# A change to a kernel

A Trainium2 kernel in raw Bass. Each change is traced through the code before it is run; then its result is given, and at the end why.

## The inputs

From the reference program:

~~~python
D_MODEL = 1024
BATCH = 1
SEQ = 512
DEPTH = 1
CONV_WIDTH = D_MODEL
CONV_K = 3
HEAD_DIM = 64
N_Q_HEADS = 8
N_KV_HEADS = 2
GQA_GROUP = N_Q_HEADS // N_KV_HEADS
WINDOW = 128
BLOCK = WINDOW
ROPE_THETA = 10000.0
Q_WIDTH = N_Q_HEADS * HEAD_DIM
KV_WIDTH = N_KV_HEADS * HEAD_DIM
D_FF = 2816
FFN_CONV_K = 3
EPS = 1e-5
IN_SIZES = (CONV_WIDTH, CONV_WIDTH, CONV_WIDTH, Q_WIDTH, KV_WIDTH, KV_WIDTH, D_MODEL, D_MODEL)
IN_WIDTH = sum(IN_SIZES)
IN_SPLITS = tuple(int(c) for c in np.cumsum(IN_SIZES)[:-1])
N_SB_HEADS = 8
N_FOX_HEADS = 8
SB_WIDTH = N_SB_HEADS * HEAD_DIM
FOX_WIDTH = N_FOX_HEADS * HEAD_DIM
MIX_WIDTH = SB_WIDTH + FOX_WIDTH
IN_WIDTH_2 = 3 * SB_WIDTH + 3 * FOX_WIDTH + N_FOX_HEADS
BLOCK_Q = 128
N_MOD = 9
EPS_2 = 1e-6
_drawn_inputs = setup_inputs
def setup_inputs(seed=0):
    out = dict(first_inputs(seed))
    for name, value in second_inputs(seed + 1).items():
        if name != "x":
            out[name + "_2"] = value
    return out
def setup_inputs(seed=0):
    import zlib
    import numpy as np
    out = dict(_drawn_inputs(seed))
    spreads = {}
    factors = {'b_attn_out': 4.341,
     'sinks': 5.548,
     'norm_ffn_w': 3.777,
     'ffn_conv_b': 5.4,
     'b_mod_2': 3.639,
     'g_ffn1_2': 6.342,
     'g_mix_2': 4.565,
     'g_q_2': 8.0,
     'g_k_2': 8.0,
     'g_ffn2_2': 7.942}
    for name, (base, spread) in spreads.items():
        noise = np.random.default_rng([zlib.crc32(name.encode()), seed]).standard_normal(out[name].shape)
        drawn = base * np.exp(spread * noise) if base else spread * noise
        out[name] = jnp.asarray(drawn.astype(out[name].dtype))
    for name, factor in factors.items():
        out[name] = (out[name] * factor).astype(out[name].dtype)
    return out
~~~

## The kernel

This version passes the check below. Parts that the changes do not touch are left out, as marked.

~~~python
from contextlib import ExitStack
import numpy as np
import concourse.bass as bass
from concourse import mybir
from concourse.alu_op_type import AluOpType as ALU
ACT = mybir.ActivationFunctionType
F32 = mybir.dt.float32
F32R = mybir.dt.float32r
I32 = mybir.dt.int32
AX_X = mybir.AxisListType.X
P = 128
SEQ = 512
TB = SEQ // P
D_MODEL = 1024
KC = D_MODEL // P
HEAD_DIM = 64
# ... lines 17 to 22 left out
N_FOX = 8
# ... lines 24 to 54 left out
W_N = 2 * P
# ... lines 56 to 75 left out
U = {}
def stage_units(name, strips):
    U[name] = len(UNITS)
# ... lines 79 to 85 left out
def ffn_units(name, a, a0, b, b0, down):
    t0 = 0
    for part, tiles in enumerate(FF_PARTS):
        stage_units((name, "up", part), [s for t in range(t0, t0 + tiles) for s in ((a, a0 + t * P, 0, KC), (b, b0 + t * P, 0, KC))])
# ... lines 90 to 98 left out
THIRD = [U[n] + 2 for n in ((0, "up", 0), (1, "up", 0), "gate_f", (2, "up", 0))]
MOD_AT = {}
for _u in range(U["mix_out"] + 2, U[0, "down", 2]):
    _m = sum(map(len, MOD_AT.values()))
    MOD_AT[_u] = list(range(_m, min(_m + (2 if 0 <= _u - U[0, "down", 0] < KC else 1), MOD_CHUNKS)))
# ... lines 104 to 109 stand in the diff
    for _p in range(3):
        Y_FILL[_f, _p] = 16 + _f * FF_TILES + sum(FF_PARTS[:_p])
def constants():
    c = np.zeros((P, N_CONST), np.float32)
    p, f = np.arange(P)[:, None], np.arange(P)[None, :]
    half = HEAD_DIM // 2
    c[:, C_IDENT:C_IDENT + P] = p == f
    c[:, C_ROT:C_ROT + P] = np.where(f % HEAD_DIM < half, -1.0 * (p == f + half), 1.0 * (p == f - half))
# ... lines 118 to 126 left out
    c[:, C_FREQ] = np.float32(ROPE_THETA) ** (-(2.0 * (np.arange(P) % half)).astype(np.float32) / HEAD_DIM)
# ... lines 128 to 134 left out
def f32(t):
    return t.bitcast(F32)
def two_blocks(nc, d, out):
    ctx = ExitStack()
    with ctx:
        def sb(name, shape, dt=F32, stack=ctx):
            return stack.enter_context(nc.sbuf_tensor(name, shape, dt))
        def sem(name):
            return ctx.enter_context(nc.semaphore(name))
# ... lines 144 to 167 left out
        rstd = sb("rstd", [P, SEQ])
# ... lines 169 to 171 left out
        t_a = [sb(f"t_a{n}", [P, SEQ + 2]) for n in range(2)]
        t_b = [sb(f"t_b{n}", [P, SEQ]) for n in range(2)]
        sb("align", [P, 32])
        u_hi = sb("u_hi", [P, KC, SEQ], F32R)
        u_lo = sb("u_lo", [P, KC, SEQ], F32R)
# ... lines 177 to 221 left out
        ps = ctx.enter_context(nc.psum_tensor("ps", [P, 8, SEQ], F32))
# ... lines 223 to 226 left out
        raw_in = [sem(f"raw_in{n}") for n in range(SLOTS)]
        hi_cut, lo_cut, unit_done = sem("hi_cut"), sem("lo_cut"), sem("unit_done")
        bank_read = [sem(f"bank_read{n}") for n in range(2)]
        first_in, const_in, pos_landed, row_landed = (sem(n) for n in ("first_in", "const_in", "pos_landed", "row_landed"))
        x_landed = [sem(f"x_landed{tb}") for tb in range(TB)]
        vec_landed = [sem(f"vec_landed{t}") for t in range(len(VEC_TILES))]
        x_turned, x_set, vec_turned, vec_set = (sem(n) for n in ("x_turned", "x_set", "vec_turned", "vec_set"))
        warm_set, row_root, row_scaled, half_turned, half_hi, half_lo = (
            sem(n) for n in ("warm_set", "row_root", "row_scaled", "half_turned", "half_hi", "half_lo"))
        pool_set, const_set, tables_set = sem("pool_set"), sem("const_set"), sem("tables_set")
        angle_set, silu_c_set = sem("angle_set"), sem("silu_c_set")
        act_own, dve_own, pe_own = sem("act_own"), sem("dve_own"), sem("pe_own")
# ... lines 239 to 244 stand in the diff
        hidden_pre = sem("hidden_pre")
        rotated, roped, v_turned, v_set, k_copied, kv_set = (
            sem(n) for n in ("rotated", "roped", "v_turned", "v_set", "k_copied", "kv_set"))
        q_hi_set, q_lo_set, v_hi_set, v_lo_set = (sem(n) for n in ("q_hi_set", "q_lo_set", "v_hi_set", "v_lo_set"))
        w_scored, w_peak, w_exped, w_prob, w_turned, w_valued, w_out = (
            sem(n) for n in ("w_scored", "w_peak", "w_exped", "w_prob", "w_turned", "w_valued", "w_out"))
        p_hi_set, p_lo_set = sem("p_hi_set"), sem("p_lo_set")
        o_hi_set, o_lo_set, gated, g_set, ga_set, at_set = (
            sem(n) for n in ("o_hi_set", "o_lo_set", "gated", "g_set", "ga_set", "at_set"))
        mod_in = [sem(f"mod_in{n}") for n in range(MOD_RING)]
        mod_taken, mod_turned, mod_summed, mod_set = (sem(n) for n in ("mod_taken", "mod_turned", "mod_summed", "mod_set"))
        f_set, f_turned, f_sum, f_log, f_exp, fc_summed, fc_set, fc_turned, nf_set, aux_set = (
            sem(n) for n in ("f_set", "f_turned", "f_sum", "f_log", "f_exp", "fc_summed", "fc_set", "fc_turned", "nf_set", "aux_set"))
        proj_v, pv_turned = sem("proj_v"), sem("pv_turned")
        st_q_hi, st_q_lo, st_v_hi = (sem(n) for n in ("st_q_hi", "st_q_lo", "st_v_hi"))
        at_scored, at_valued, at_out, p_cut, pt_hi = (sem(n) for n in ("at_scored", "at_valued", "at_out", "p_cut", "pt_hi"))
        sb_soft, sb_kept, sb_masked, sb_later, sb_exped = (sem(n) for n in ("sb_soft", "sb_kept", "sb_masked", "sb_later", "sb_exped"))
        head_sq, head_total, head_root, head_normed = (sem(n) for n in ("head_sq", "head_total", "head_root", "head_normed"))
        fx_peak, fx_exped, fx_prob, fx_turned = (sem(n) for n in ("fx_peak", "fx_exped", "fx_prob", "fx_turned"))
        out_turned, out_copied, out_written = sem("out_turned"), sem("out_copied"), sem("out_written")
# ... lines 265 to 279 left out
        plain_r = t_a[0][:, 2:2 + SEQ]
        v_t = t_a[0][:, 2:2 + SEQ]
        pos32 = t_a[1][:, 2:2 + SEQ]
        ang, rnd, cos_t, sin_t = att_a[:, 0:SEQ], att_a[:, SEQ:2 * SEQ], att_b[:, 0:SEQ], att_b[:, SEQ:2 * SEQ]
        w_mod = d["w_mod_2"][0]
        out_tok = out[0].rearrange("(t p) n -> p t n", p=P)
        GAIN = {"mix": lambda c: vcol("norm_mix_w", c), "ffn0": lambda c: vcol("norm_ffn_w", c)}
        SHIFT = {"mix": None, "ffn0": None}
        for _s, _name in enumerate(("ffn1", "mix2", "ffn2")):
# ... lines 289 to 294 stand in the diff
        def half(h):
            return slice(h * HALF, (h + 1) * HALF)
        def half_bank(h, c):
            return ps[:, 2 + (h * KC + c) % TURN_BANKS, 0:HALF]
        def win_pieces(n):
# ... lines 300 to 302 left out
        def load_vec(e, t):
            for name, n in VEC_TILES[t]:
                r = VEC[name] - t * P
                src = d[name]
                axes = "abcd"[:len(src.shape)]
                flat = src.rearrange(" ".join(axes) + " -> (" + " ".join(axes) + ")") if len(axes) > 1 else src
# ... lines 309 to 341 left out
        def scalar(e):
# ... lines 343 to 356 left out
            def root(which):
                for h in range(2):
                    e.wait_ge(total_done, 2 * SQ[which] + h + 1)
                    after_own(e.activation(rstd[:, half(h)], total_bank(h), ACT.Ln, bias=EPS_COL[EPS_OF[which]], scale=1.0 / D_MODEL))
                    e.activation(rstd[:, half(h)], rstd[:, half(h)], ACT.Exp, scale=-0.5).then_inc(rstd_set, 1)
            def norm(which, first_unit, groups=0):
                cut_hi(first_unit + 2)
                root(which)
                if groups:
                    e.wait_ge(mod_set, groups)
                if first_unit:
                    e.wait_ge(unit_done, first_unit)
                f = FILL[which]
                shift = SHIFT[which] or (lambda c: 0.0)
# ... lines 371 to 381 stand in the diff
                    cut_hi(u + 2)
                    if which and c >= 2:
                        e.wait_ge(summed, SQ[which] * N_SUM + c - 1)
                    if which and c < KC - 1:
                        e.wait_ge(bank_read[u % 2], u // 2 + 1)
                        e.activation(t_b[c % 2][:, :], x[:, c, :], ACT.Square).then_inc(squared, 1)
                    elif which:
                        e.preload_act_table_set(LN_EXP)
                        cut_hi(u + 3)
                        for h in range(2):
                            if h == 0:
                                e.wait_ge(x_half, SQ[which] + 1)
                            else:
                                e.wait_ge(bank_read[u % 2], u // 2 + 1)
                            e.activation(t_b[c % 2][:, half(h)], x[:, c, half(h)], ACT.Square).then_inc(squared, 1)
            load_vec(e, 0)
            e.dma_start(pos32.bitcast(I32), d["positions"].broadcast_to([P, SEQ])).then_inc(pos_landed, 16)
            def row_norm(tb):
# ... lines 400 to 403 left out
                after_own(e.activation(row_r[:, tb:tb + 1], ssq[:, tb:tb + 1], ACT.Ln, bias=EPS_COL[EPS1], scale=1.0 / D_MODEL))
                e.activation(row_r[:, tb:tb + 1], row_r[:, tb:tb + 1], ACT.Exp, scale=-0.5).then_inc(row_root, 1)
            def first_hi(h, c):
# ... lines 407 to 409 left out
                e.activation(u_hi[:, c, half(h)], half_bank(h, c), ACT.Copy, scale=GAIN["mix"](c)).then_inc(half_hi if h == 0 else u_hi_set, 1)
# ... lines 411 to 424 left out
            for n, c in enumerate(QKV):
# ... lines 426 to 430 left out
                dst = q1[:, c, :] if c < 4 else (k1[:, 0, :] if c == 4 else v_t)
                e.activation(dst, ubank(u), ACT.Identity, bias=vcol("b_in", IN1["q"] // P + c)).then_inc(bank_read[u % 2], 1)
# ... lines 433 to 451 left out
            def stage_values(v_src):
                for h in range(2):
                    cols = slice(HEAD_DIM * h, HEAD_DIM * (h + 1))
                    e.activation(v_hi[:, :, h, cols], v_src(h), ACT.Copy).then_inc(v_hi_set, 1)
            def win_exp(n, head):
# ... lines 457 to 461 left out
                e.activation(es, nm, ACT.Exp, bias=sink_c[:, head:head + 1]).then_inc(w_exped, 1)
# ... lines 463 to 468 left out
            for r in range(4):
                for j in range(2):
                    t = 2 * r + j
                    for s, sec in enumerate(("cc", "cx", "cb", "gc")):
# ... lines 473 to 491 left out
                        if sec == "cc":
# ... lines 493 to 496 left out
                            e.activation(t_b[j][:, :], ubank(u), ACT.Identity, bias=vcol("b_in", IN1["cc"] // P + t)).then_inc(bank_read[u % 2], 1)
                        elif sec == "cb":
                            e.wait_ge(bank_read[u % 2], u // 2 + 1)
                            e.activation(y_hi[:, t, :], t_b[j][:, :], ACT.Copy).then_inc(y_hi_set, 1)
                        elif sec == "gc":
                            e.wait_ge(unit_done, u + 1)
                            e.activation(g_conv[:, t, :], ubank(u), ACT.Sigmoid, bias=vcol("b_in", IN1["gc"] // P + t)).then_inc(bank_read[u % 2], 1)
# ... lines 504 to 510 left out
            for t in range(KC):
# ... lines 512 to 516 left out
                e.activation(t_b[t % 2][:, :], ubank(u), ACT.Sigmoid, bias=vcol("b_in", IN1["ga"] // P + t)).then_inc(bank_read[u % 2], 1)
                cut_hi(u + 3)
                e.wait_ge(hidden_set, t + 1)
                e.activation(y_hi[:, t, :], t_b[t % 2][:, :], ACT.Copy).then_inc(y_hi_set, 1)
            residual(U["mix_out"], "ffn0")
            def ffn(f, last=None):
                for part, tiles in enumerate(FF_PARTS):
                    u0 = U[f, "up", part]
                    y0 = Y_FILL[f, part]
                    for t in range(tiles):
# ... lines 527 to 532 left out
                        if f == 0:
                            e.activation(t_a[j][:, 2:2 + SEQ], ubank(u), ACT.Copy).then_inc(bank_read[u % 2], 1)
                            e.wait_ge(hidden_pre, KC + g + 1)
                            e.activation(t_b[j][:, :], t_b[j][:, :], ACT.Silu).then_inc(hidden_act, 1)
                        else:
                            if t < 2:
                                e.wait_ge(u_lo_set, (FILL[f"ffn{f}"] + 1) * KC)
                            e.activation(t_b[j][:, :], ubank(u), ACT.Silu).then_inc(bank_read[u % 2], 1)
                        cut_hi(u + 3)
                        e.wait_ge(bank_read[(u + 1) % 2], (u + 1) // 2 + 1)
                        e.activation(y_hi[:, t, :], t_b[j][:, :], ACT.Copy).then_inc(y_hi_set, 1)
                    if part < 2:
                        residual(U[f, "down", part])
                if last:
                    residual(U[f, "down", 2], last)
            norm("ffn0", U[0, "up", 0])
# ... lines 549 to 554 stand in the diff
            norm("mix2", U["gate_f"], 3)
            p0 = U["proj"]
            NF = TB * N_FOX
            fa, fe, fl = (gate[:, n * NF:(n + 1) * NF] for n in range(3))
            def stage_q(q_src, n0):
# ... lines 560 to 568 left out
            def stage_v(i):
                u = p0 + 3 * i + 2
                e.wait_ge(pv_turned, i + 1)
                for h in range(2):
                    cols = slice(HEAD_DIM * h, HEAD_DIM * (h + 1))
                    e.activation(v_hi[:, :, h, cols], ubank(u).rearrange("p (t n) -> p t n", n=P)[:, :, cols], ACT.Copy).then_inc(st_v_hi, 1)
            def sb_soft_plus(i, n):
# ... lines 576 to 581 left out
                e.activation(a[:, :], a[:, :], ACT.Ln, bias=1.0).then_inc(sb_soft, 1)
# ... lines 583 to 586 left out
            def fox_exp(i, n):
# ... lines 588 to 590 left out
                for b in range(TB):
                    j = TB - 1 - b
                    ins = e.activation(att[n][:, TRI_OFF[j]:TRI_OFF[j] + TRI_N[j]], tri(slot_banks(i, n), j), ACT.Exp,
                                       bias=nm[:, b:b + 1], accum_out=den[:, b:b + 1])
# ... lines 595 to 599 left out
            def square_q(t):
                e.wait_ge(head_normed, 2 * t)
                e.wait_ge(bank_read[(p0 + 3 * (N_SB + t)) % 2], (p0 + 3 * (N_SB + t)) // 2 + 1)
                e.activation(t_b[0][:, :], fq[:, :], ACT.Square).then_inc(head_sq, 1)
            def square_k(t):
                e.wait_ge(bank_read[(p0 + 3 * (N_SB + t) + 1) % 2], (p0 + 3 * (N_SB + t) + 1) // 2 + 1)
                e.activation(t_b[1][:, :], fk[:, :], ACT.Square).then_inc(head_sq, 1)
            def roots(i, t):
# ... lines 608 to 611 left out
                for c in range(2):
                    e.activation(t_b[c][:, :], t_b[c][:, :], ACT.Exp, scale=-0.5).then_inc(head_root, 1)
# ... lines 614 to 622 left out
            def fill_head(c):
                e.activation(u_hi[:, c, :], heads[:, c, :], ACT.Copy).then_inc(u_hi_set, 1)
# ... lines 625 to 627 left out
            e.wait_ge(u_lo_set, (FILL["mix2"] + 1) * KC)
            e.activation(t_b[0][:, :], ubank(u), ACT.Copy).then_inc(bank_read[u % 2], 1)
# ... lines 630 to 638 left out
            e.activation(fe, fe, ACT.Ln, bias=1.0).then_inc(f_log, 1)
# ... lines 640 to 674 left out
            for i in range(N_SB, N_STEPS):
# ... lines 676 to 685 left out
                if last:
# ... lines 687 to 689 left out
                    e.activation(u_hi[:, i, :], bank(slot_banks(i, 0)[0]), ACT.Copy).then_inc(u_hi_set, 1)
# ... lines 691 to 703 left out
                if i + 2 == N_STEPS:
                    e.activation(u_hi[:, i, :], bank(slot_banks(i, 0)[0]), ACT.Copy).then_inc(u_hi_set, 1)
# ... lines 706 to 711 left out
            residual(U["w_o"], "ffn2")
            norm("ffn2", U[2, "up", 0], 4)
            ffn(2)
            u0 = U[2, "down", 2]
            for c in range(KC + 1):
                if c < KC:
                    cut_hi(u0 + c + 2)
                if c:
                    dst = out_sb[:, c - 1, :]
                    e.wait_ge(out_turned, c)
                    e.activation(dst, bank(2 + (c - 1) % 4), ACT.Copy).then_inc(out_copied, 1)
        def vector(e):
# ... lines 724 to 729 left out
            def cut_lo(u):
# ... lines 731 to 736 left out
                e.tensor_tensor(w_lo[u % SLOTS][:, 0:n_k, :], w_raw[u % SLOTS][:, 0:n_k, :], f32(w_hi[u % SLOTS][:, 0:n_k, :]), ALU.subtract).then_inc(lo_cut, 1)
            def add_square(which, c):
                n = SQ[which] * N_SUM + c
                e.wait_ge(squared, SQ[which] * N_SQ + c + 1)
                if which == "ffn1":
                    if c == 0:
                        e.tensor_scalar(ssum_b[:, :], t_b[0][:, :], w2e[:, 0:1], None, ALU.mult).then_inc(summed_b, 1)
                    else:
                        e.wait_ge(summed_b, c)
                        e.scalar_tensor_tensor(out=ssum_b[:, :], in0=t_b[c % 2][:, :], scalar=w2e[:, c:c + 1], in1=ssum_b[:, :],
                                               op0=ALU.mult, op1=ALU.add).then_inc(summed_b, 1)
                if c == 0:
                    if SQ[which]:
                        e.wait_ge(total_done, 2 * SQ[which])
                    e.tensor_copy(ssum[:, :], t_b[0][:, :]).then_inc(summed, 1)
                else:
                    e.wait_ge(summed, n)
                    e.tensor_tensor(ssum[:, :], ssum[:, :], t_b[c % 2][:, :], ALU.add).then_inc(summed, 1)
            def norm(which, first_unit):
                f = FILL[which]
                n0 = SQ[which] * N_NORM
                def low(c, cols=slice(0, SEQ), ready=None):
                    if ready is None:
# ... lines 760 to 785 stand in the diff
                    u = u0 + c
                    cut_lo(u + 2)
                    e.wait_ge(unit_done, u + 1)
                    if u0 == U[1, "down", 0] and c == 0:
                        e.wait_ge(x_final, KC)
                    halves = [half(0), half(1)] if which and c == KC - 1 else [slice(0, SEQ)]
                    for cols in halves:
                        if gain is None:
                            ins = e.tensor_tensor(x[:, c, cols], x[:, c, cols], ubank(u)[:, cols], ALU.add)
                        else:
                            ins = e.scalar_tensor_tensor(out=x[:, c, cols], in0=ubank(u)[:, cols], scalar=gain(c), in1=x[:, c, cols], op0=ALU.mult, op1=ALU.add)
                        ins.then_inc(bank_read[u % 2] if cols is halves[-1] else x_half, 1)
                    if which == "ffn1" and 0 <= c - 2 < MOD_BANKS[0]:
                        mod_sum(0, c - 2)
                    if which and c < KC - 1:
                        add_square(which, c)
# ... lines 802 to 807 left out
            def mod_sum(g, k):
                t = MOD_GROUPS[g][0] + 4 * k
                e.wait_ge(mod_turned, sum(MOD_BANKS[:g]) + k + 1)
                e.tensor_reduce(mod[:, t:t + 4], bank(2 + k).rearrange("p (t n) -> p t n", n=P), AX_X, ALU.add).then_inc(mod_summed, 1)
            def mod_finish(g):
                t0, t1 = MOD_GROUPS[g]
                e.wait_ge(mod_summed, sum(MOD_BANKS[:g + 1]))
                after_own(e.tensor_tensor(mod[:, t0:t1], mod[:, t0:t1], vec[:, VEC["b_mod_2"] + t0:VEC["b_mod_2"] + t1], ALU.add))
                def mod_gain(s):
# ... lines 817 to 819 left out
                    ins = e.scalar_tensor_tensor(out=gain, in0=sc, scalar=1.0, in1=vec[:, g_col:g_col + KC], op0=ALU.add, op1=ALU.mult)
# ... lines 821 to 825 left out
                def mod_factor(s):
                    ga = mod[:, (3 * s + 2) * KC:(3 * s + 3) * KC]
                    return e.tensor_scalar(gains[:, (3 + s) * KC:(4 + s) * KC], ga, 1.0, 0.5 if s != 1 else 1.0, ALU.add, ALU.mult)
                if g == 0:
                    ins = mod_gain(0)
                elif g == 1:
                    ins = mod_factor(0)
                elif g == 2:
# ... lines 834 to 840 left out
            def mod_chunk(m):
# ... lines 842 to 846 left out
                else:
                    e.wait_ge(mod_taken, m)
                    e.scalar_tensor_tensor(out=acc, in0=r, scalar=c_act[:, k:k + 1], in1=acc, op0=ALU.mult, op1=ALU.add).then_inc(mod_taken, 1)
            def conv(dst, src, w_col, last_sem, bias=None):
# ... lines 851 to 855 left out
                e.scalar_tensor_tensor(out=dst, in0=src[:, 0:SEQ], scalar=w_col(0), in1=dst, op0=ALU.mult, op1=ALU.add).then_inc(last_sem, 1)
# ... lines 857 to 866 left out
            def first_lo(h, c):
                e.wait_ge(half_hi if h == 0 else u_hi_set, c + 1)
                e.scalar_tensor_tensor(out=u_lo[:, c, half(h)], in0=half_bank(h, c), scalar=GAIN["mix"](c), in1=f32(u_hi[:, c, half(h)]),
                                       op0=ALU.mult, op1=ALU.subtract).then_inc(half_lo if h == 0 else u_lo_set, 1)
# ... lines 871 to 908 left out
            def rope(n):
                dst = q1[:, n - 1, :] if n else k1[:, 0, :]
# ... lines 911 to 914 left out
                e.tensor_tensor(dst, t_b[0][:, :], t_b[1][:, :], ALU.add).then_inc(roped, 1)
# ... lines 916 to 921 left out
            def stage_heads(n, q_src, k_src, v_src):
                e.wait_ge(q_hi_set, 2 * n + 1)
                e.scalar_tensor_tensor(out=q_lo2, in0=q_src, scalar=SCALE, in1=f32(q_hi2), op0=ALU.mult, op1=ALU.subtract).then_inc(q_lo_set, 1)
                e.wait_ge(q_hi_set, 2 * n + 2)
                e.tensor_tensor(k_lo2, k_src, f32(k_hi2), ALU.subtract).then_inc(q_lo_set, 1)
                if v_src is not None:
                    stage_values(n, v_src)
            def stage_values(n, v_src):
                for h in range(2):
                    cols = slice(HEAD_DIM * h, HEAD_DIM * (h + 1))
                    e.wait_ge(v_hi_set, 2 * n + h + 1)
                    e.tensor_tensor(v_lo[:, :, h, cols], v_src(h), f32(v_hi[:, :, h, cols]), ALU.subtract).then_inc(v_lo_set, 1)
# ... lines 934 to 948 left out
            def cut_banks(pieces, n0):
                for i, (b, at, w) in enumerate(pieces):
                    e.wait_ge(p_hi_set, n0 + i + 1)
                    e.tensor_tensor(w_p_lo[:, at:at + w], ps[:, b, 0:w], f32(w_p_hi[:, at:at + w]), ALU.subtract).then_inc(p_lo_set, 1)
# ... lines 953 to 1013 left out
            def ffn(f, gain=None, last=None, final=False):
                for part, tiles in enumerate(FF_PARTS):
                    u0 = U[f, "up", part]
                    y0 = Y_FILL[f, part]
                    for t in range(tiles):
# ... lines 1019 to 1033 left out
                        e.tensor_tensor(y_lo[:, t, :], t_b[j][:, :], f32(y_hi[:, t, :]), ALU.subtract).then_inc(y_lo_set, 1)
# ... lines 1035 to 1070 left out
            def stage_v(i):
                u = p0 + 3 * i + 2
                e.wait_ge(st_v_hi, 2 * i + 2)
                for h in range(2):
                    cols = slice(HEAD_DIM * h, HEAD_DIM * (h + 1))
# ... lines 1076 to 1082 left out
            def sb_cut(n, ready, n0):
                first = own[0]
                for k in range(4):
                    if k < 3:
                        _, at, w = PACKED[k]
                        e.wait_ge(ready, n0 + k + 1)
                        e.tensor_copy(p_hi[n][:, at:at + w], att[n][:, at:at + w]).then_inc(dve_own, 1)
                        own[0] += 1
                    if k:
                        _, at, w = PACKED[k - 1]
                        e.wait_ge(dve_own, first + k)
                        e.tensor_tensor(p_lo[n][:, at:at + w], att[n][:, at:at + w], f32(p_hi[n][:, at:at + w]), ALU.subtract).then_inc(p_cut, 1)
            def fox_peak(i, n):
# ... lines 1096 to 1103 left out
                e.tensor_tensor(nm, forget, mx, ALU.subtract).then_inc(fx_peak, 1)
# ... lines 1105 to 1113 left out
            def fox_cut(i, n):
                for k, (b, at, w) in enumerate(packed(slot_banks(i, n))):
                    e.wait_ge(pt_hi, 6 * (i - N_SB) + 3 * n + k + 1)
                    e.tensor_tensor(p_lo[n][:, at:at + w], ps[:, b, 0:w], f32(p_hi[n][:, at:at + w]), ALU.subtract).then_inc(p_cut, 1)
# ... lines 1118 to 1130 left out
            def fill_head(pos):
                c = HEAD_ORDER[pos]
                e.wait_ge(u_hi_set, FILL["heads"] * KC + pos + 1)
                e.tensor_tensor(u_lo[:, c, :], heads[:, c, :], f32(u_hi[:, c, :]), ALU.subtract).then_inc(u_lo_set, 1)
# ... lines 1135 to 1139 left out
            e.tensor_tensor(fa.rearrange("p (t n) -> p t n", n=N_FOX), bank(6).rearrange("p (t n) -> p t n", n=P)[:, :, P - N_FOX:P],
                            bf_c[:, :].unsqueeze(1).broadcast_to([P, TB, N_FOX]), ALU.add).then_inc(f_sum, 1)
            e.wait_ge(f_log, 1)
            e.scalar_tensor_tensor(out=fl, in0=fa, scalar=0.0, in1=fe, op0=ALU.min, op1=ALU.subtract).then_inc(f_exp, 1)
# ... lines 1144 to 1171 left out
            for i in range(N_SB, N_STEPS):
# ... lines 1173 to 1181 left out
                if last:
                    fox_cut(i, 1)
                    cut_lo(u + 3)
                    e.wait_ge(u_hi_set, FILL["heads"] * KC + KC)
                    e.tensor_tensor(u_lo[:, i, :], bank(slot_banks(i, 0)[0]), f32(u_hi[:, i, :]), ALU.subtract).then_inc(u_lo_set, 1)
# ... lines 1187 to 1193 left out
                if i + 2 == N_STEPS:
                    for pos in range(4):
                        fill_head(pos)
                    e.wait_ge(u_hi_set, FILL["heads"] * KC + 5)
                    e.tensor_tensor(u_lo[:, i, :], bank(slot_banks(i, 0)[0]), f32(u_hi[:, i, :]), ALU.subtract).then_inc(u_lo_set, 1)
                stage_v(i + 1)
                if i + 2 == N_STEPS:
                    for pos in range(5, 7):
                        fill_head(pos)
            residual(U["w_o"], lambda c: factor(1, c), "ffn2")
# ... lines 1204 to 1209 stand in the diff
            e.memset(small[:, 2:3], EPS1 * EPS2).then_inc(pool_set, 1)
            e.memset(t_a[0][:, 0:2], 0.0).then_inc(pool_set, 1)
# ... lines 1212 to 1220 stand in the diff
                e.tensor_copy(pick[:, t, :], consts[:, C_PICK + t:C_PICK + t + 1].broadcast_to([P, P])).then_inc(pool_set, 1)
            for m in range(2 * N_SB):
                a = att[m % 2]
                e.wait_ge(sb_kept, m + 1)
# ... lines 1225 to 1230 left out
            e.wait_ge(sb_masked, 6 * N_SB)
            e.wait_ge(pool_set, 15)
            e.tensor_copy(gates, nf[:, :]).then_inc(aux_set, 1)
            for n, at in enumerate((32, HEAD_DIM + 32)):
# ... lines 1235 to 1240 stand in the diff
                e.dma_start(out_tok[:, :, c * P:(c + 1) * P], src.rearrange("p (t n) -> p t n", n=P)).then_inc(out_written, 16)
            e.wait_ge(out_written, 16 * KC)
        def tensor(e):
            def mm(out_, lhsT, rhs, start, stop=True, skip=False):
# ... lines 1245 to 1251 left out
            def unit(u, acts, ready=None):
# ... lines 1253 to 1257 left out
                elif u >= 2 and u not in THIRD:
                    e.wait_ge(bank_read[u % 2], u // 2)
                for k in range(n_k):
                    if ready:
                        e.wait_ge(ready[0], ready[1] + k + 1)
                    ins = three(ubank(u), (w_hi[c][:, k, :], w_lo[c][:, k, :]), (acts[0][:, k, :], acts[1][:, k, :]), k == 0, k == n_k - 1)
                ins.then_inc(unit_done, 1)
# ... lines 1265 to 1271 stand in the diff
                        e.wait_ge(bank_read[v % 2], v // 2)
                for k in range(KC):
                    e.wait_ge(u_hi_set, ready + k + 1)
                    for v in (u, u + 1):
# ... lines 1276 to 1282 stand in the diff
                            ins.then_inc(unit_done, 1)
            u_act, y_act, o_act = (u_hi, u_lo), (y_hi, y_lo), (o_hi, o_lo)
            def total(which, sums=ssum, last=ones):
                e.wait_ge(summed, (SQ[which] + 1) * N_SUM)
                for h in range(2):
                    mm(total_bank(h), ones[:, :], sums[:, half(h)], True, False)
                for h in range(2):
                    e.wait_ge(squared, SQ[which] * N_SQ + KC + h)
                    mm(total_bank(h), last[:, :], t_b[1][:, half(h)], False, True).then_inc(total_done, 1)
            def turn_half(tb, c):
                n = tb // 2 * KC + c
                if n >= TURN_BANKS:
# ... lines 1295 to 1297 left out
                    else:
                        e.wait_ge(u_lo_set, v - KC)
# ... lines 1300 to 1302 left out
            def half_strip(u, h, k):
                if k == 0 and h == 0:
                    e.wait_ge(lo_cut, u + 1)
                e.wait_ge(half_lo if h == 0 else u_lo_set, k + 1)
                ins = three(ubank(u)[:, half(h)], (w_hi[u][:, k, :], w_lo[u][:, k, :]), (u_hi[:, k, half(h)], u_lo[:, k, half(h)]), k == 0, k == KC - 1)
# ... lines 1308 to 1344 left out
            def rotate(n):
                dst = q1[:, n - 1, :] if n else k1[:, 0, :]
# ... lines 1347 to 1352 left out
                mm(bank(4 + n % 2), consts[:, C_ROT:C_ROT + P], dst, True, True).then_inc(rotated, 1)
# ... lines 1354 to 1407 left out
            def win_turn(n):
                e.wait_ge(w_prob, n + 1)
                for j in range(TB):
                    for b in range(j, min(j + 2, TB)):
                        src = att_a[:, b * W_N + (0 if b > j else P):b * W_N + (P if b > j else W_N)]
                        at = (j % 2) * W_N + (b - j) * P
                        ins = turn(ps[:, 2 + 2 * (n % 2) + j // 2, at:at + P], src)
# ... lines 1415 to 1429 left out
            for r in range(4):
                for step in range(8):
# ... lines 1432 to 1440 left out
                    unit(U["conv"] + 8 * r + step, u_act)
            for c in range(KC):
                unit(U["conv_out"] + c, y_act, (y_lo_set, 0) if c == 0 else None)
            for t in range(KC):
                unit(U["merge"] + 2 * t, u_act)
                unit(U["merge"] + 2 * t + 1, o_act, (o_lo_set, 0) if t == 0 else None)
            for c in range(KC):
                unit(U["mix_out"] + c, y_act, (y_lo_set, Y_FILL["merge"]) if c == 0 else None)
# ... lines 1449 to 1455 stand in the diff
                        break
                    if f == 1 and part == 0:
                        mod_turn(2)
                    for c in range(KC):
# ... lines 1460 to 1474 left out
            total("ffn0")
            keep_busy(18)
            ffn(0)
            e.wait_ge(summed_b, KC - 1)
            e.wait_ge(w2_set, 1)
            total("ffn1", ssum_b, w2_last)
            mm(bank(5), ones[:, :], ssum[:, :], True, False)
            mm(bank(5), ones[:, :], t_b[1][:, :], False, True).then_inc(plain_total, 1)
            mod_turn(1)
            ffn(1)
            total("mix2")
# ... lines 1486 to 1503 left out
            def second_head_free(i):
                if i == 0:
                    e.wait_ge(nf_set, 1)
                elif i + 1 == N_STEPS:
                    e.wait_ge(u_lo_set, FILL["heads"] * KC + 5)
                else:
                    e.wait_ge(at_out, i)
            def sb_suffix(i, n):
                for t in range(TB):
                    e.wait_ge(p_cut, cuts_before(i) + 3 * n + TRI_BANK[t] + 1)
                    for j in range(t + 1):
                        dst = tri(slot_banks(i, n), j)[:, (t - j) * P:]
                        for pp in (p_hi[n], p_lo[n]):
                            mm(dst, (tri_neg if t == j else ones_neg)[:, :], pp[:, TRI_OFF[t]:TRI_OFF[t] + TRI_N[t]], False, skip=True)
# ... lines 1518 to 1551 left out
            def head_totals(i, t):
# ... lines 1553 to 1556 left out
                for c in range(2):
                    e.wait_ge(head_sq, 2 * t + c + 1)
                    mm(bank(slot_banks(i, 0)[1 + c]), consts[:, C_HEADS:C_HEADS + P], t_b[c][:, :], True, True).then_inc(head_total, 1)
            def open_strip(c):
                u = U["w_o"] + c
                e.wait_ge(lo_cut, u + 1)
                if c < 2:
                    e.wait_ge(bank_read[u % 2], u // 2)
                for pos in range(KC - 1):
                    e.wait_ge(u_lo_set, FILL["heads"] * KC + pos + 1)
                    head_product(u, pos)
# ... lines 1568 to 1574 stand in the diff
                ins = turn(ps[:, 6, tb * P:(tb + 1) * P], t_b[0][:, tb * P:(tb + 1) * P])
            ins.then_inc(f_turned, 1)
            unit(p0 + 2, u_act)
            e.wait_ge(f_exp, 1)
            for tb in range(TB):
                dst = ps[:, 6, tb * N_FOX:(tb + 1) * N_FOX]
                for t in range(tb + 1):
                    ins = mm(dst, consts[:, C_TRIU:C_TRIU + P] if t == tb else ones[:, :], fl[:, t * N_FOX:(t + 1) * N_FOX], t == 0, t == tb)
# ... lines 1583 to 1588 left out
            for i in range(N_STEPS):
# ... lines 1590 to 1606 left out
                unit(u, u_act)
                if i < N_SB:
                    unit(u + 1, u_act)
                    sb_suffix(i, 0)
                    sb_suffix(i, 1)
                else:
                    fox_turn(i, 0)
                    unit(u + 1, u_act)
# ... lines 1615 to 1617 left out
                unit(u + 2, u_act)
# ... lines 1619 to 1621 left out
            e.wait_ge(u_lo_set, (FILL["heads"] + 1) * KC)
# ... lines 1623 to 1661 left out
~~~

## The check

Each version is built for the chip and then run in the instruction-level simulator with its race detector on. The run must end, and the outputs must be finite and agree with the reference within bounds. A version can fail by a data race, a semaphore race, a deadlock, NaN or inf, wrong values, a read of memory that it has not written, or a refusal by the build. The simulator fills memory that was never written with NaN and refuses most reads of bytes that still belong to an earlier tile. The race detector takes semaphore waits and drains, with what follows from them, as order. Queue order serves between TensorE's matmuls and transposes, except in the row-tile case below; on another engine it does not order a compute instruction's write after an earlier compute instruction's read, whatever the distance. It also counts as data races, when nothing orders them, two engines on one PSUM bank and 32-partition quadrant, reads included; two matmuls from different row tiles of one tiling mode into one bank and quadrant; and two Pool instructions in which different Q7 cores both read or both write the same 16 partitions, the cores being counted from each operand's start partition. A wait on an engine's compute instruction covers its earlier compute instructions. Most reads of SBUF or PSUM bytes last written under another tensor's name are refused, padding included.

## Change 1, to the kernel above

~~~diff
--- before.py
+++ after.py
@@ -104,6 +104,7 @@
 assert sum(map(len, MOD_AT.values())) == MOD_CHUNKS
 FILL = {"mix": 0, "ffn0": 1, "ffn1": 2, "mix2": 3, "heads": 4, "ffn2": 5}
 N_SQ, N_SUM, N_NORM = KC + 1, KC - 1, KC + 1
+POOL_TILES = (1, 3, 5)
 SQ = {"ffn0": 0, "ffn1": 1, "mix2": 2, "ffn2": 3}
 Y_FILL = {"conv": 0, "merge": 8}
 for _f in range(3):
@@ -239,6 +240,7 @@
         squared, summed, total_done, rstd_set = (sem(n) for n in ("squared", "summed", "total_done", "rstd_set"))
         normed, u_hi_set, u_lo_set = (sem(n) for n in ("normed", "u_hi_set", "u_lo_set"))
         x_half, first_half_hi = sem("x_half"), sem("first_half_hi")
+        pool_lo = sem("pool_lo")
         w2_set = sem("w2_set")
         summed_b, plain_total, plain_root, x_final = (sem(n) for n in ("summed_b", "plain_total", "plain_root", "x_final"))
         hidden_set, y_hi_set, y_lo_set, hidden_act = (sem(n) for n in ("hidden_set", "y_hi_set", "y_lo_set", "hidden_act"))
@@ -289,6 +291,8 @@
             GAIN[_name] = lambda c, s=_s: gains[:, s * KC + c:s * KC + c + 1]
             SHIFT[_name] = lambda c, s=_s: mod[:, 3 * s * KC + c:3 * s * KC + c + 1]
         EPS_OF = {"mix": EPS1, "ffn0": EPS1, "ffn1": EPS1 * EPS2, "mix2": EPS2, "ffn2": EPS2}
+        def scaled_tile(c):
+            return (t_b[c // 2 % 2][:, :], t_a[c // 2 % 2][:, 2:2 + SEQ])[c % 2]
         def total_bank(h):
             return ps[:, AUX - h, half(h)]
         ssq, row_r = small[:, 32:36], small[:, 36:40]
@@ -371,11 +375,11 @@
                 n0 = SQ[which] * N_NORM
                 for h in range(2):
                     e.wait_ge(normed, n0 + h + 1)
-                    ins = e.activation(u_hi[:, 0, half(h)], t_b[0][:, half(h)], ACT.Identity, bias=shift(0))
+                    ins = e.activation(u_hi[:, 0, half(h)], scaled_tile(0)[:, half(h)], ACT.Identity, bias=shift(0))
                     ins.then_inc(first_half_hi if h == 0 else u_hi_set, 1)
                 for c in range(1, KC):
                     e.wait_ge(normed, n0 + c + 2)
-                    e.activation(u_hi[:, c, :], t_b[c % 2][:, :], ACT.Identity, bias=shift(c)).then_inc(u_hi_set, 1)
+                    e.activation(u_hi[:, c, :], scaled_tile(c), ACT.Identity, bias=shift(c)).then_inc(u_hi_set, 1)
             def residual(u0, which=None):
                 for c in range(KC):
                     u = u0 + c
@@ -549,6 +553,7 @@
             ffn(0, "ffn1")
             norm("ffn1", U[1, "up", 0], 1)
             e.wait_ge(plain_total, 1)
+            e.wait_ge(pool_lo, len(POOL_TILES) * (SQ["ffn1"] + 1))
             after_own(e.activation(plain_r, bank(5), ACT.Ln, bias=EPS_COL[EPS1], scale=1.0 / D_MODEL))
             e.activation(plain_r, plain_r, ACT.Exp, scale=-0.5).then_inc(plain_root, 1)
             ffn(1, "mix2")
@@ -760,26 +765,31 @@
                         e.wait_ge(u_hi_set, f * KC + c + 1)
                     else:
                         e.wait_ge(*ready)
-                    dst, src, hi = u_lo[:, c, cols], t_b[c % 2][:, cols], f32(u_hi[:, c, cols])
+                    dst, src, hi = u_lo[:, c, cols], scaled_tile(c)[:, cols], f32(u_hi[:, c, cols])
                     if SHIFT[which] is None:
                         return e.tensor_tensor(dst, src, hi, ALU.subtract)
                     return e.scalar_tensor_tensor(out=dst, in0=src, scalar=SHIFT[which](c), in1=hi, op0=ALU.add, op1=ALU.subtract)
                 def scaled(c, cols=slice(0, SEQ)):
-                    e.scalar_tensor_tensor(out=t_b[c % 2][:, cols], in0=x[:, c, cols], scalar=GAIN[which](c), in1=rstd[:, cols],
+                    e.scalar_tensor_tensor(out=scaled_tile(c)[:, cols], in0=x[:, c, cols], scalar=GAIN[which](c), in1=rstd[:, cols],
                                            op0=ALU.mult, op1=ALU.mult).then_inc(normed, 1)
                 cut_lo(first_unit + 2)
                 for h in range(2):
                     e.wait_ge(rstd_set, 2 * SQ[which] + h + 1)
                     scaled(0, half(h))
-                if which == "ffn1":
-                    e.wait_ge(plain_total, 1)
                 scaled(1)
                 low(0, half(0), (first_half_hi, SQ[which] + 1))
                 low(0, half(1)).then_inc(u_lo_set, 1)
-                for c in range(2, KC):
-                    e.wait_ge(u_lo_set, f * KC + c - 1)
+                if which == "ffn1":
+                    e.wait_ge(plain_total, 1)
+                scaled(2)
+                for c in range(3, KC):
+                    if c % 2 == 0:
+                        e.wait_ge(u_lo_set, f * KC + c - 3)
+                    elif c > 4:
+                        e.wait_ge(pool_lo, SQ[which] * len(POOL_TILES) + c // 2 - 1)
                     scaled(c)
-                    low(c - 1).then_inc(u_lo_set, 1)
+                    if c - 1 not in POOL_TILES:
+                        low(c - 1).then_inc(u_lo_set, 2)
                 low(KC - 1).then_inc(u_lo_set, 1)
             def residual(u0, gain=None, which=None):
                 for c in range(KC):
@@ -1204,6 +1214,14 @@
             norm("ffn2", U[2, "up", 0])
             ffn(2, lambda c: factor(2, c))
         def gpsimd(e):
+            def low_parts(which):
+                for c in POOL_TILES:
+                    e.wait_ge(u_hi_set, FILL[which] * KC + c + 1)
+                    dst, src, hi = u_lo[:, c, :], scaled_tile(c), f32(u_hi[:, c, :])
+                    if SHIFT[which] is None:
+                        e.tensor_tensor(dst, src, hi, ALU.subtract).then_inc(pool_lo, 1)
+                    else:
+                        e.scalar_tensor_tensor(out=dst, in0=src, scalar=SHIFT[which](c), in1=hi, op0=ALU.add, op1=ALU.subtract).then_inc(pool_lo, 1)
             e.memset(ones[:, :], 1.0).then_inc(pool_set, 1)
             e.memset(small[:, 0:1], EPS1).then_inc(pool_set, 1)
             e.memset(small[:, 1:2], EPS2).then_inc(pool_set, 1)
@@ -1212,9 +1230,12 @@
             e.memset(t_a[1][:, 0:2], 0.0).then_inc(pool_set, 1)
             for t in (v_hi, v_lo):
                 e.memset(f32(t[:]), 0.0).then_inc(pool_set, 1)
+            low_parts("ffn0")
+            low_parts("ffn1")
             e.wait_ge(mod_turned, sum(MOD_BANKS))
             for t in (v_hi, v_lo):
                 e.memset(f32(t[:]), 0.0).then_inc(pool_set, 1)
+            low_parts("mix2")
             e.wait_ge(unit_done, U["gate_f"])
             e.memset(f_wide[:, :, :], 0.0).then_inc(pool_set, 1)
             for t in range(N_STEPS - N_SB):
@@ -1235,6 +1256,7 @@
                 rows = slice(at, at + N_FOX)
                 e.wait_ge(aux_set, n + 1)
                 e.tensor_tensor(gates[rows, :], nf[rows, :], f32(gates[rows, :]), ALU.subtract).then_inc(aux_set, 1)
+            low_parts("ffn2")
             for c in range(KC):
                 src = out_sb[:, c, :]
                 e.wait_ge(out_copied, c + 1)
@@ -1265,7 +1287,8 @@
             def keep_busy(n, b=2):
                 for _ in range(n):
                     mm(ps[:, b, 0:2 * P], ones_r[:, :], mask_win[:, :], True, True)
-            def unit_pair(u, acts, ready):
+            def unit_pair(u, acts, which):
+                ready = FILL[which] * KC
                 for v in (u, u + 1):
                     e.wait_ge(lo_cut, v + 1)
                     if v >= 2:
@@ -1276,7 +1299,10 @@
                         c = v % SLOTS
                         mm(ubank(v), w_hi[c][:, k, :], acts[0][:, k, :], k == 0, False)
                         mm(ubank(v), w_lo[c][:, k, :], acts[0][:, k, :], False, False)
-                    e.wait_ge(u_lo_set, ready + k + 1)
+                    if k in POOL_TILES:
+                        e.wait_ge(pool_lo, len(POOL_TILES) * SQ[which] + POOL_TILES.index(k) + 1)
+                    else:
+                        e.wait_ge(u_lo_set, ready + k + 1)
                     for v in (u, u + 1):
                         ins = mm(ubank(v), w_hi[v % SLOTS][:, k, :], acts[1][:, k, :], False, k == KC - 1)
                         if k == KC - 1:
@@ -1449,7 +1475,7 @@
             def ffn(f):
                 for part, tiles in enumerate(FF_PARTS):
                     if part == 0:
-                        unit_pair(U[f, "up", 0], u_act, FILL[f"ffn{f}"] * KC)
+                        unit_pair(U[f, "up", 0], u_act, f"ffn{f}")
                     for t in range(2 if part == 0 else 0, 2 * tiles):
                         unit(U[f, "up", part] + t, u_act)
                     if f == 2 and part == 2:
@@ -1568,7 +1594,7 @@
             def head_product(u, pos):
                 k, w = HEAD_ORDER[pos], u % SLOTS
                 return three(ubank(u), (w_hi[w][:, k, :], w_lo[w][:, k, :]), (u_hi[:, k, :], u_lo[:, k, :]), pos == 0, pos == KC - 1)
-            unit_pair(u, u_act, FILL["mix2"] * KC)
+            unit_pair(u, u_act, "mix2")
             unit(p0 + 1, u_act)
             e.wait_ge(bank_read[u % 2], u // 2 + 1)
             for tb in range(TB):
~~~

### Trace

1. The diff, in order.
- Constants: `POOL_TILES = (1, 3, 5)` and the semaphore `pool_lo`.
- `scaled_tile(c)`: even c gives `t_b[c//2%2]`, odd c gives columns 2 to 513 of `t_a[c//2%2]`.
- ScalarE `norm` reads `scaled_tile`. A `pool_lo` wait goes before `plain_r` is written.
- VectorE `norm`: new tiles, moved `plain_total` wait, new reuse waits, `u_lo_set` stepped by 2, low parts 1, 3 and 5 dropped.
- Pool: `low_parts` for ffn0, ffn1, mix2 and ffn2 writes `u_lo` and increments `pool_lo`.
- TensorE `unit_pair`: takes `which`, and waits `pool_lo` for k = 1, 3, 5. Two callers change.

2. Tile map. c = 0..7 gives t_b0, t_a0, t_b1, t_a1, t_b0, t_a0, t_b1, t_a1. Pool reads t_a0, t_a1, t_a0 for tiles 1, 3, 5. The slice is 512 wide and starts 8 bytes in, so it is aligned for fp32 and leaves the zeroed columns 0:2 intact.

3. Does `u_lo_set` still total 8 per fill? `low(0, half(1))` gives 1. In the loop, c = 3, 5, 7 run low(2), low(4), low(6) at +2 each, reaching 3, 5, 7; c = 4 and 6 skip low(3) and low(5). The final low(7) gives 8. TensorE waits base+1, +3, +5, +7, +8 for k = 0, 2, 4, 6, 7, and each is met exactly by the low part it needs. The heads fill, base 32, is undisturbed. Only VectorE increments here, so no two increments can trade places.

4. Is +2 legal on a compute instruction? The Trainium skill's key constraints say compute semaphores increment by 1, listed beside 16 for DMA. The language describes `then_inc(sem, n)` with a count. No printed line shows a compute step of 2 being refused or accepted, so a small build risk stays.

5. `pool_lo` counts. Pool runs ffn0, ffn1, mix2, ffn2 with SQ 0, 1, 2, 3, giving 1-3, 4-6, 7-9, 10-12. TensorE waits `3*SQ + index + 1`: for mix2, 7, 8, 9. These match, and only Pool increments.

6. VectorE reuse, with f*8 as base. Tile 4 rewrites t_b0 after `u_lo_set` base+1: low(0) has finished, and its second half waited for `u_hi_set` base+1, so ScalarE's reads are also done. Tile 6 rewrites t_b1 after base+3, met by low(2), issued in trip c = 3 before trip 6. Tile 5 rewrites t_a0 after `pool_lo` 3*SQ + 5//2 - 1 = 3*SQ+1, Pool's tile 1. Tile 7 rewrites t_a1 after 3*SQ+2, tile 3. Pool waited for `u_hi_set` before reading, so ScalarE's reads of the same tiles are covered too.

7. Who held the tiles before tiles 1, 2 and 3? For t_b1 it is TensorE's total. `total_done` passes through `rstd_set` to VectorE. In ffn1 the extra product from `t_b[1]` into bank 5 increments `plain_total`, and VectorE waits for it just before `scaled(2)`, the first t_b1 write. Moving `scaled(1)` ahead of that wait is harmless because tile 1 is now t_a0, which no total reads.

8. For t_a0 and t_a1 before ffn1: the FFN convolution reads t_a and ends in `hidden_pre`; ScalarE waits for it, then issues Silu and `y_hi_set`, which feed VectorE again. Some VectorE lines there are left out, but the printed ScalarE wait gives the return path. Tile 7 of a previous norm is released through `u_lo_set`, TensorE and `unit_done`.

9. `plain_r` is t_a0. Could ScalarE overwrite it while Pool reads tile 5? ScalarE waits `pool_lo >= 3*(1+1) = 6`, which is Pool's ffn1 tile 5. That wait also covers ScalarE's own earlier read, since Pool's tile 5 waited for that `u_hi_set`. Before mix2 writes t_a0 again, VectorE has waited `x_final >= KC` in the residual; the lines that increment `x_final` are left out.

10. Later writers of t_a and t_b. In `ffn(0)` ScalarE copies `ubank(u)` into t_a[j]; reading the bank rests on the unit being done, and `unit_pair` increments `unit_done` only at k = 7, after all three `pool_lo` waits. The copy therefore follows Pool's reads. Waits on `(FILL+1)*KC` before t_b writes still suffice, as t_b holds only even tiles, all lowered on VectorE.

11. Pool's data. `u_hi_set` base+c+1 orders u_hi, and through `normed` it orders the scaled tile. The shift columns of `mod` were waited for by ScalarE through `mod_set` before its first u_hi. Earlier TensorE reads of u_lo are ordered because ScalarE waited `unit_done >= first_unit`. Later `unit` calls follow `unit_pair` on TensorE, which has already waited for Pool.

12. Pool legality. All operands are SBUF, 128 partitions from 0, fp32 in and float32r out. No PSUM is touched, as the skill's GPSIMD page requires. Each core stays on its own partitions, so consecutive low parts do not cross. The `gates[rows]` instructions start at 32 and 96, a different core assignment; ffn2's low parts follow far downstream, through `aux_set` consumers (left out), w_o and `u_hi_set`. `scalar_tensor_tensor` on Pool is an operand form that the skill does not list either way.

13. Can Pool's queue deadlock? ffn0 and ffn1 precede its `mod_turned` wait. That count completes in ffn(1) at `mod_turn(3)`, after `unit_pair` has consumed ffn1's parts, and ahead of mix2. The v_hi memset does not gate ffn1. `f_wide` is now cleared after mix2's low parts; its consumers are left out, though the `unit_done, U["gate_f"]` wait already placed it at that boundary. ffn2's parts precede only output DMAs, which need ffn2 finished. ScalarE's wait for 6 follows all eight of its u_hi writes, so no cycle closes.

14. Weighing. Counts, tile reuse and aliases close. The riskiest new access is ScalarE's `plain_r` write over t_a0, closed by `e.wait_ge(pool_lo, len(POOL_TILES) * (SQ["ffn1"] + 1))`. What remains is a build question over the step of 2 and Pool's operand form. The forecast is a pass.

Verdict before the run: it passes the check (chance of passing: 84 in 100).

### Result

The version was refused by the build.

~~~text
ValueError: I-5484: Engine Pool is invalid for TensorScalarPtr instruction. Must be DVE. A scalar_tensor_tensor runs only on the Vector engine (DVE), and the compiler refuses the program. Use nc.vector.scalar_tensor_tensor
  line 1686, in kernel: two_blocks(nc, d, out)
  line 1672, in two_blocks: block.gpsimd(gpsimd)
  line 1234, in gpsimd: low_parts("ffn1")
  line 1224, in low_parts: e.scalar_tensor_tensor(out=dst, in0=src, scalar=SHIFT[which](c), in1=hi, op0=ALU.add, op1=ALU.subtract).then_inc(pool_lo, 1)
~~~

## Trying a fix

The message says that `scalar_tensor_tensor` is refused on Pool and runs only on DVE. Line 1234 is `low_parts("ffn1")`, and line 1224 is the call in its else branch. `low_parts("ffn0")` got through because `SHIFT["ffn0"]` is None, so it issues `tensor_tensor`. The fills ffn1, mix2 and ffn2 have a shift and all take the refused branch that the change added. Steps 12 and 14 left this form open as a build risk. A repair must keep tiles 1, 3 and 5 on Pool and still form (scaled + shift) - hi. Two `tensor_tensor` calls do so: one adds the broadcast `mod` column in place in the fp32 tile, the next subtracts `hi`. The second reads what the first wrote, so it needs a semaphore wait between them. Mending the shared branch covers all three fills.

~~~diff
--- before.py
+++ after.py
@@ -241,5 +241,5 @@
         normed, u_hi_set, u_lo_set = (sem(n) for n in ("normed", "u_hi_set", "u_lo_set"))
         x_half, first_half_hi = sem("x_half"), sem("first_half_hi")
-        pool_lo = sem("pool_lo")
+        pool_lo, pool_shifted = sem("pool_lo"), sem("pool_shifted")
         w2_set = sem("w2_set")
         summed_b, plain_total, plain_root, x_final = (sem(n) for n in ("summed_b", "plain_total", "plain_root", "x_final"))
@@ -1222,5 +1222,7 @@
                         e.tensor_tensor(dst, src, hi, ALU.subtract).then_inc(pool_lo, 1)
                     else:
-                        e.scalar_tensor_tensor(out=dst, in0=src, scalar=SHIFT[which](c), in1=hi, op0=ALU.add, op1=ALU.subtract).then_inc(pool_lo, 1)
+                        e.tensor_tensor(src, src, SHIFT[which](c).broadcast_to([P, SEQ]), ALU.add).then_inc(pool_shifted, 1)
+                        e.wait_ge(pool_shifted, len(POOL_TILES) * (SQ[which] - 1) + POOL_TILES.index(c) + 1)
+                        e.tensor_tensor(dst, src, hi, ALU.subtract).then_inc(pool_lo, 1)
             e.memset(ones[:, :], 1.0).then_inc(pool_set, 1)
             e.memset(small[:, 0:1], EPS1).then_inc(pool_set, 1)
~~~

Both instructions use the form that ffn0 already built on Pool. `pool_shifted` runs 1 to 9 over SQ 1 to 3, matching its waits. The in-place write follows ScalarE's read through `u_hi_set`, and every reuse of the tile still waits for `pool_lo`, which the last read increments. The rounding of the sum stays fp32. New risks are the broadcast operand and one more semaphore; older ones are the step of 2 and the left-out users of `t_a`. A pass is likelier than not. Chance of passing: 77 in 100.

The patched version passed the check.

The run confirms that two Pool `tensor_tensor` calls with a broadcast operand, and the step of 2 on `u_lo_set`, pass the check; the patched version was not run on a chip. The patch cures the fault and keeps tiles 1, 3 and 5 on Pool. It gives up the fused operation: each shifted tile takes two Pool instructions and a wait between them, and its scaled tile is overwritten. Of the two calls, only the second has exactly the form that ffn0 had built; the first adds in place and takes a broadcast operand. No run tested the `pool_shifted` wait alone.

## Why change 1 failed

The deciding rule is the one that the message states: an opcode has to be allowed on the engine that issues it, whatever its operands are, and `scalar_tensor_tensor` is allowed on the Vector engine alone. Before the change the line was safe because the same expression stood only in `low`, inside VectorE's `norm`, which lowered all eight tiles.

On a chip. The build refuses this version, so no program exists and nothing reaches a chip.

The trace in hindsight. Step 12 reached the deciding line and let it go: "`scalar_tensor_tensor` on Pool is an operand form that the skill does not list either way." It checked memory, partitions and dtypes, but left open whether the opcode itself exists on Pool. Step 14 then named the form as a build question and still forecast a pass.

The printed code gave a warning. Every `scalar_tensor_tensor` in the printed kernel before the change is on VectorE, while Pool's printed compute instructions are `memset`, `tensor_copy` and `tensor_tensor`; the diff gives Pool a new opcode. That contrast does not prove a refusal, but it made the risk larger than a 16 percent remainder. The Trainium skill's GPSIMD page names `tensor_tensor`, `iota`, `memset` and `tensor_copy` among Pool's operations.

Step 4's doubt about a step of 2 on `u_lo_set` was unfounded for this check: the patched version keeps `low(c - 1).then_inc(u_lo_set, 2)` and passes. Step 3's recount, a total of 8 per fill, holds. The ordering steps could not be run for the refused version; the patched version keeps its counts and reuse waits and passes with the race detector on.

To carry over. When a change moves an instruction to another engine, check that the opcode itself is allowed on that engine, apart from its operands; `scalar_tensor_tensor` is refused on Pool, while `tensor_tensor` on the same tiles is accepted.
